# A change to a kernel

A Trainium2 kernel in raw Bass. Each change is traced through the code before it is run; then its result is given, and at the end why.

## The inputs

From the reference program:

~~~python
D_MODEL = 1024
BATCH = 1
SEQ = 128
DEPTH = 1
DEC_BATCH = 1
DEC_SEQ = 1024
PAST_LEN = 128
GRID_W = 64
ML_HEADS = 4
ML_DK = 128
ML_DV = 128
ML_WIDTH = ML_HEADS * ML_DV
HG_HEADS = 4
HG_DK = 128
HG_DV = 128
HG_WIDTH = HG_HEADS * HG_DV
AT_HEADS = 8
AT_KV_HEADS = 2
AT_GROUP = AT_HEADS // AT_KV_HEADS
AT_HD = 64
AT_WIDTH = AT_HEADS * AT_HD
N_BRANCH = 3
BRANCH_W = ML_WIDTH
FFN_HIDDEN = -(-8 * D_MODEL // (3 * 256)) * 256
CHUNK = 64
Q_BLOCK = 128
ROPE_THETA = 10000.0
EPS = 1e-6
IN_SIZES = (ML_HEADS * ML_DK, ML_HEADS * ML_DK, ML_WIDTH, ML_WIDTH, 2 * 2 * ML_HEADS,
            HG_HEADS * HG_DK, 2 * HG_HEADS * HG_DK, HG_WIDTH, HG_WIDTH,
            AT_HEADS * AT_HD, AT_KV_HEADS * AT_HD, AT_KV_HEADS * AT_HD, N_BRANCH * D_MODEL)
IN_COLS = 2 * ML_HEADS * ML_DK + 2 * ML_WIDTH + 4 * ML_HEADS + 3 * HG_HEADS * HG_DK + 2 * HG_WIDTH + (AT_HEADS + 2 * AT_KV_HEADS) * AT_HD + N_BRANCH * D_MODEL
~~~

The reference program's inputs, by name, type and shape:

~~~text
x_prompt: float32 [1, 128, 1024]
x_sample: float32 [1, 1024, 1024]
c: float32 [1, 1024]
cache_k: float32 [1, 1, 128, 2, 64]
cache_v: float32 [1, 1, 128, 2, 64]
state_ml_C: float32 [1, 1, 2, 4, 128, 128]
state_ml_n: float32 [1, 1, 2, 4, 128]
state_ml_m: float32 [1, 1, 2, 4]
state_hg_S: float32 [1, 1, 2, 4, 128, 128]
c_ctx: float32 [1024]
w_ada: float32 [1, 1024, 6144]
b_ada: float32 [1, 6144]
norm1_g: float32 [1, 1024]
norm2_g: float32 [1, 1024]
w_in: float32 [1, 1024, 8464]
ml_gate_b: float32 [1, 2, 2, 4]
ml_norm_g: float32 [1, 512]
hg_lb_logits: float32 [1, 2, 512]
hg_norm_g: float32 [1, 512]
q_norm_g: float32 [1, 64]
k_norm_g: float32 [1, 64]
w_branch: float32 [1, 3, 512, 1024]
w_out: float32 [1, 1024, 1024]
w_ffn_in: float32 [1, 1024, 5632]
w_ffn_out: float32 [1, 2816, 1024]
final_g: float32 [1024]
~~~

## The kernel

This version passes the check below. Parts that the changes do not touch are left out, as marked.

~~~python
from contextlib import ExitStack
import concourse.bass as bass
import numpy as np
from concourse import mybir
F32 = mybir.dt.float32
F32R = mybir.dt.float32r
I32 = mybir.dt.int32
BF16 = mybir.dt.bfloat16
ALU = mybir.AluOpType
ACT = mybir.ActivationFunctionType
AX = mybir.AxisListType
P = 128
D = 1024
KD = D // P
CTX, LAT = 128, 1024
T = CTX + LAT
NT = T // P
# ... lines 18 to 40 left out
GR = 32 + 4
# ... lines 42 to 92 left out
def columns(v, link, g, cols, n, done, lo=0, hi=KD):
    b0 = 24 * n
    cols = cols.rearrange("p (t v) -> p t v", v=2)
    shift, scale = slice(lo, hi), slice(KD + lo, KD + hi)
    wide = lambda x: x.unsqueeze(2).broadcast_to([P, hi - lo, 2])
    link(v.tensor_tensor(g.mcol[:, scale, :], cols[:, scale, :], wide(g.vcol[:, b0 + KD + lo:b0 + KD + hi]), ALU.add))
    link(v.tensor_scalar(g.mcol[:, scale, :], g.mcol[:, scale, :], 1.0, None, ALU.add))
    link(v.tensor_tensor(g.mod[:, 2 * n, lo:hi, :], g.mcol[:, scale, :], wide(g.vcol[:, 48 + 8 * n + lo:48 + 8 * n + hi]), ALU.mult))
    v.tensor_tensor(g.mod[:, 2 * n + 1, lo:hi, :], cols[:, shift, :], wide(g.vcol[:, b0 + lo:b0 + hi]), ALU.add).then_inc(done, 1)
def front(nc, g):
    io, ps = g.io, g.ps
# ... lines 104 to 108 left out
    with Phase(nc, "prj") as ph:
# ... lines 110 to 115 left out
        with nc.sbuf_tensor("prj_wf", [P, 16 * D], F32) as wide_f:
# ... lines 117 to 119 left out
        late = [wide_f[:, 8 * D + 4 * D * n:8 * D + 4 * D * n + 4 * D] for n in range(2)]
# ... lines 121 to 128 left out
        bias, m0 = ph.sb("bias", [GR, 2]), ph.sb("m0", [GR, 1])
# ... lines 130 to 133 left out
        KH = KD // 2
        SPLITS = ([(0, k) for k in range(KH)] + [(1, k) for k in range(KH)] + [(2, 0)]
                  + [(0, k) for k in range(KH, KD)] + [(1, k) for k in range(KH, KD)] + [(2, k) for k in range(1, KD)])
# ... lines 137 to 139 left out
        TS = KH * HT
        BL = 512
        LOW, HIGH = slice(0, KH), slice(KH, KD)
        rows_k = lambda x: x.rearrange("p (k n) -> p k n", n=HT)
        part = lambda ks, a: [x[:, ks, HT * a:HT * a + HT] for x in g.h]
        raw_t = {"t1": rows_k(both[:, 0:TS]), "t2": rows_k(g.scratch[:, 0:TS]), "t3": rows_k(wide_f[:, 0:TS]),
                 "t4": rows_k(wide_f[:, 2 * TS:3 * TS])}
# ... lines 147 to 160 left out
        sums = [wide_f[:, 15 * D + BL * n:15 * D + BL * n + BL] for n in range(2)]
# ... lines 162 to 177 left out
        xs_done, turned, turn_ev, h_full, h_split = (ph.sem(n) for n in ("xs_done", "turned", "turn_ev", "h_full", "h_split"))
# ... lines 179 to 213 left out
        def _(sp):
# ... lines 215 to 244 left out
            sp.dma_start(bias[:], io["ml_gate_b"]).then_inc(gin, 16)
            with nc.allow_non_contiguous_dma(reason="one column"):
                sp.dma_start(m0[:], io["ml_m0"]).then_inc(gin, 16)
            for b in range(1, TB):
                if b == 3:
                    sp.wait_ge(turned, 24)
# ... lines 251 to 306 left out
        def _(gp):
# ... lines 308 to 319 left out
            gp.wait_ge(turned, 24)
# ... lines 321 to 325 left out
        def _(pe):
            def turn(n):
# ... lines 328 to 331 left out
                if gi_ == 2:
# ... lines 333 to 335 left out
                    else:
                        pe.wait_ge(h_full, nth(2, k - 2))
# ... lines 338 to 343 left out
                mm.then_inc(turned, 1)
# ... lines 345 to 418 left out
            for k in range(KH):
                gate_step(0, k, (0,))
            ada_product(2)
            for k in range(KH):
# ... lines 423 to 428 left out
            for k in range(KH, KD):
                gate_step(0, k, (0,))
            for k in range(KH, KD):
# ... lines 432 to 463 left out
            for f in range(NFQ):
                for n, name in enumerate(ORDER):
# ... lines 466 to 472 left out
                    for q, (lo_, hi_) in enumerate(Q):
# ... lines 474 to 477 left out
                        for k in range(KH):
                            mm = three_passes(pe, ps[:, BANK[n][q], 0:hi_ - lo_], [x[:, k * P:k * P + P] for x in weight_of(f, n)],
                                              [x[:, lo_:hi_] for x in token_rows(name, k)],
                                              k == 0 and n not in CONTINUES, k == KH - 1, n in CONTINUES)
# ... lines 482 to 489 left out
        def _(act):
# ... lines 491 to 494 left out
            def keep_turn(n):
                t0, nt = GROUPS[n // KD]
                act.wait_ge(turned, n + 1)
                act.activation(full[:, n % KD, t0 * P:(t0 + nt) * P], ps[:, n % 4, 0:nt * P], ACT.Copy).then_inc(turn_ev, 1)
            def modulate(n, k):
                t0, nt = GROUPS[n]
                at, who = slice(t0 * P, (t0 + nt) * P), min(n, 1)
# ... lines 502 to 505 left out
                else:
                    act.wait_ge(turned, 2 * KD + k + 1)
                    x = ps[:, 4 + k % 2, 0:nt * P]
                act.activation(full[:, k, at], x, ACT.Identity,
                               bias=g.mod[:, 1, k, who:who + 1], scale=g.mod[:, 0, k, who:who + 1]).then_inc(h_full, 1)
# ... lines 511 to 569 left out
            for n in range(2):
                for k in range(KH):
# ... lines 572 to 578 left out
            for n in range(2):
                for k in range(KH, KD):
# ... lines 581 to 590 left out
            for b in range(1, TB):
                if b not in BLOCKS:
                    hi(b + 1)
                for i in range(NT):
# ... lines 595 to 603 left out
                    if b == 1 and i == 7:
                        act.wait_ge(absd, 1)
                        act.activation(cum, cum, ACT.Exp, scale=-1.0).then_inc(lns, 1)
                        act.wait_ge(lns, 1)
                        act.activation(cum, cum, ACT.Ln, bias=1.0).then_inc(lns, 1)
# ... lines 609 to 646 left out
        def _(v):
# ... lines 648 to 655 left out
            def scale(n):
# ... lines 657 to 660 left out
            def split(n, k):
                t0, nt = GROUPS[n]
                at = slice(t0 * P, (t0 + nt) * P)
                v.wait_ge(h_full, nth(n, k))
# ... lines 665 to 678 left out
            def gates():
                for j in range(6):
                    ty, at = j % 2, slice(j // 2 * TH, j // 2 * TH + TH)
                    v.wait_ge(g_mm, j + 1)
                    v.tensor_scalar((gi, gf)[ty][:, at], ps[0:GR, 6 + ty, 0:TH], bias[:, ty:ty + 1], None, ALU.add).then_inc(g_taken, 1)
# ... lines 684 to 732 left out
            scale(0)
            scale(1)
# ... lines 735 to 738 left out
            columns(v, link, g, COLS, 0, mod_done, 0, KH)
            for n in range(2):
                for k in range(KH):
                    split(n, k)
            mod_row(2)
            scale(2)
# ... lines 745 to 747 left out
            columns(v, link, g, COLS, 0, mod_done, KH, KD)
            for n in range(2):
                for k in range(KH, KD):
# ... lines 751 to 770 left out
            def difference(name, a, b, more=()):
                to = raw_t[name]
                counted(v.tensor_tensor(to, a, b, ALU.subtract))
                for x, op in more:
                    counted(v.tensor_tensor(to, to, x, op))
# ... lines 776 to 784 left out
            v.wait_ge(turned, 24)
# ... lines 786 to 793 left out
            for n, to in enumerate((raw_t["t4"],)):
                counted(v.tensor_tensor(to, b21[0], plain(high_t["t2"]), ALU.subtract))
                counted(v.tensor_tensor(to, to, plain(low_t["t2"]), ALU.subtract))
                counted(v.tensor_tensor(to, to, b21[1], ALU.add))
# ... lines 798 to 904 left out
class Fill:
    def __init__(self, nc, hs, g, rows):
        sb = lambda name, shape, dt=F32: hs.enter_context(nc.sbuf_tensor(f"fill_{name}", shape, dt))
        with nc.sbuf_tensor("fill_rows", [98, 512], F32) as g.grow:
            pass
        third = sb("st2", [P, 512])
        with nc.sbuf_tensor("fill_xt", [P, NT, D], F32) as g.xt:
            pass
        with nc.sbuf_tensor("fill_scratch", [P, 6 * KD * P + 2 * TH], F32) as g.scratch:
            pass
        with nc.sbuf_tensor("fill_scratchr", [P, 6 * KD * P + 2 * TH], F32R) as g.scratchr:
# ... lines 916 to 930 left out
    def _next(self, who, n, most):
        lo = self.at[who]
        self.at[who] = min(lo + n, most)
        return range(lo, self.at[who])
# ... lines 935 to 997 left out
def mlstm(nc, g):
    io, ps = g.io, g.ps
    V1 = DK + 1
    SC, TR, CA, CB, YT, CT = range(6)
    OUT = (4, 0, 4)
    with Phase(nc, "mls") as ph:
# ... lines 1004 to 1092 left out
        def _(pe):
# ... lines 1094 to 1118 left out
            def out(h, n):
# ... lines 1120 to 1122 left out
                for d in range(2):
                    for j in range(3):
                        t = 3 * n + j
                        c = slice(t * P, t * P + P)
                        to = ps[:, OUT[n] + d, j * V1:j * V1 + V1]
                        mm = pe.matmul(to, ub[s][:, d, c], va[s][:, t, :], start=True, stop=t == 0)
                        if t:
                            mm = pe.matmul(to, wsb[:, d, c], st[:, d, t, :], start=False, stop=True)
# ... lines 1131 to 1174 left out
        def _(act):
# ... lines 1176 to 1186 left out
            def decay(h, n):
# ... lines 1188 to 1190 left out
                for d in range(2):
                    for j in range(3):
                        t = 3 * n + j
                        x = ub[s][:, d, t * P:t * P + P]
                        ins = act.activation(x, x, ACT.Exp, bias=acol[:, t, d:d + 1])
                    ins.then_inc(sem["dx"], 1)
            def work(h):
# ... lines 1198 to 1213 left out
                act.activation(ms[:], ss[:], ACT.Copy, bias=EPS, scale=1.0 / DK).then_inc(sem["ms"], 1)
# ... lines 1215 to 1222 left out
                act.activation(yt[:].rearrange("p (a n) -> p a n", a=3), ps[:, CA:CA + 3, 0:TH], ACT.Copy,
                               scale=gn[s][:, 0:1]).then_inc(sem["yte"], 1)
# ... lines 1225 to 1236 left out
        def _(v):
            link = Chain(v, sem["dve"])
            QS = DK ** -0.5
# ... lines 1240 to 1316 left out
def hgrn(nc, g):
    io, ps = g.io, g.ps
    LEVELS = 8
    OUT = (4, 5, 6)
    with Phase(nc, "hgr") as ph:
# ... lines 1322 to 1520 left out
        def _(act):
            def retain(h):
# ... lines 1523 to 1525 left out
                act.activation(kp[:], hf[:], ACT.Sigmoid, scale=-1.0).then_inc(sem["gates"], 1)
                act.activation(tot[0][:], hf[:], ACT.Sigmoid).then_inc(sem["gates"], 1)
            def work(h):
                s = h % 2
                fill.store(act, 5)
                for d in range(2):
                    act.wait_ge(sem["lmm"], 16 * h + 12 + d + 1)
                    kb, qb = far_order(d)
                    for half_ in range(2):
                        at, to = 64 * half_ + 32 * kb, 64 * half_ + 32 * qb
                        ins = act.activation(am[at:at + 32, :, to:to + 32],
# ... lines 1537 to 1539 left out
                for d in range(2):
                    act.wait_ge(sem["lmm"], 16 * h + 14 + d + 1)
                    kb, qb = far_order(d)
                    rows, to = slice(64 * kb, 64 * kb + 64), slice(64 * qb, 64 * qb + 64)
                    act.activation(am[rows, 0:5, to], ps[rows, 2 + 2 * d, 0:320].rearrange("p (t c) -> p t c", c=64), ACT.Copy)
                    act.activation(am[rows, 5:NT, to], ps[rows, 3 + 2 * d, 0:256].rearrange("p (t c) -> p t c", c=64),
# ... lines 1546 to 1560 left out
                for n in range(3):
# ... lines 1562 to 1564 left out
                    act.activation(ms[:, 3 * n:3 * n + 3], ss[:, 3 * n:3 * n + 3], ACT.Copy, bias=EPS, scale=1.0 / DK
# ... lines 1566 to 1569 left out
                for n in range(3):
                    ins = act.activation(yt[:, n * TH:n * TH + TH], ps[:, OUT[n], 0:TH], ACT.Copy, scale=gn[s][:, 0:1])
# ... lines 1572 to 1680 left out
def attention(nc, g):
    io, ps = g.io, g.ps
# ... lines 1683 to 1686 left out
    QS = HD ** -0.5
    fill = g.fill
    with Phase(nc, "att") as ph:
# ... lines 1690 to 1944 left out
        def _(act):
# ... lines 1946 to 1983 left out
            for c in range(AH):
                act.activation(prc[:, c * P:c * P + P], ps[:, 4 + c // G, c % G * P:c % G * P + P], ACT.Exp,
                               bias=mxc[:, c:c + 1], scale=QS).then_inc(sem["cex"], 1)
# ... lines 1987 to 2004 left out
            def group(i, kv, more):
# ... lines 2006 to 2008 left out
                for j in range(NT):
                    act.wait_ge(sem["s2"], 9 * n + j + 1)
                    act.wait_ge(sem["pv"], 9 * n + j + 1)
                    act.activation(pt[j % 3][:], ps[:, ST + j % 3, :], ACT.Exp, scale=QS).then_inc(sem["ex"], 1)
# ... lines 2013 to 2182 left out
def branch_tile(pe, ps, t, ws, y, banks=None, thirds=range(3)):
# ... lines 2184 to 2192 left out
def tail(nc, g):
    io, ps = g.io, g.ps
    KB, NB = 4, 3
    KH = KD // 2
    BL = 512
    with Phase(nc, "tail") as ph:
        wide = g.zb[:, 0:8 * T].rearrange("p (k t) -> p k t", t=T)
        wide_f = g.zf[:, 0:8 * T].rearrange("p (k t) -> p k t", t=T)
# ... lines 2201 to 2216 left out
        hm = [x.rearrange("p (k n) -> p k n", k=KD) for x in (free[:, 4 * D:5 * D], g.hole[:])]
        halves = lambda x, ks, a: x.rearrange("p k (v a n) -> p k v a n", a=2, n=64)[:, ks, :, a, :]
        LOW, HIGH = slice(0, KH), slice(KH, KD)
# ... lines 2220 to 2223 left out
        full = {n: halves((wide_f, g.xf[:])[at], ks, a) for n, (at, ks, a) in PLACE.items()}
# ... lines 2225 to 2227 left out
        blocks = [spare[:, KH * HT * n:KH * HT * n + KH * HT] for n in range(4)]
        blocks += [flat_wt[:, KH * HT * n:KH * HT * n + KH * HT] for n in range(2)]
        high = {n: x.rearrange("p (k v n) -> p k v n", k=KH, n=64) for n, x in zip(LATER, blocks)}
# ... lines 2231 to 2234 left out
        WT0 = 2 * KH * HT
# ... lines 2236 to 2270 left out
        CX = 8
# ... lines 2272 to 2300 left out
        pool, rstd_done, xs_done, turned = (ph.sem(n) for n in ("pool", "rstd_done", "xs_done", "turned"))
        scaled, h_full, b_hi, b_lo, t_sum = (ph.sem(n) for n in ("scaled", "h_full", "b_hi", "b_lo", "t_sum"))
# ... lines 2303 to 2330 left out
        def put_rows(eng, i, at, n):
            r, to = rows_of(i)[n], 64 * (1 - n if i == CX else n)
            eng.wait_ge(y_done, at)
            dst = g.outs["y_prompt"][r:r + 64, :] if i == CX else g.outs["y_sample"][r - CTX:r - CTX + 64, :]
            eng.dma_start(dst, y[i][to:to + 64, :]).then_inc(y_out, 16)
# ... lines 2336 to 2502 left out
                gp.tensor_tensor(s1_buf, second, fourth, ALU.add).then_inc(s_done, 1)
                gp.wait_ge(s_done, 4 * p + 1)
                gp.tensor_tensor(second, first, second, ALU.subtract).then_inc(s_done, 1)
                gp.tensor_tensor(s2_buf, s1_buf, first, ALU.subtract).then_inc(s_done, 1)
                gp.wait_ge(s_done, 4 * p + 3)
                gp.tensor_tensor(s4_buf, third, s2_buf, ALU.subtract).then_inc(s_done, 1)
            combine(0, False)
            with gp.Fori(0, NP - 1) as i:
                combine(i + 1)
            def inverse(i, early, late, n):
                gp.wait_ge(y_sq, late)
                gp.wait_ge(y_mean, early)
                gp.tensor_tensor(ms[:, i:i + 1], ms[:, i:i + 1], sq[:, n:n + 1], ALU.add).then_inc(pool, 1)
                gp.wait_ge(pool, NT + 1 + (1 if i == CX else i - 2 if i >= 4 else i + 6))
                gp.tensor_tensor(rstd[:, i:i + 1], ms[:, i:i + 1], half[:], ALU.pow).then_inc(y_rstd, 1)
            inverse(CX, 1, 2, 2 * CX + 1)
            for r in range(4):
                inverse(4 + r, 6 + r, 11 + r, 2 * (4 + r))
            for r in range(4):
                inverse(r, 2 + r, 15 + r, 2 * r + 1)
        @block.scalar
        def _(act):
            def branch_hi(n, k):
                act.wait_ge(y_in[k], 16)
                act.activation(ys[n][:, k, :], ys[n][:, KB + k, :].bitcast(F32), ACT.Copy).then_inc(y_hi, 1)
            def weight_hi(n, s):
                act.wait_ge(w_in[s], 16)
                act.wait_ge(mm_done, 4 + 4 * s)
                act.activation(w[0][s], raw[s], ACT.Copy).then_inc(w_hi, 1)
            def out_hi(k):
                act.wait_ge(wo_in[k % 4], 16 * (k // 4) + 16)
                act.wait_ge(mm_done, 8 if k < 4 else 12 if k < 6 else 16)
                act.activation(wo[k][0], quarter[k % 4], ACT.Copy).then_inc(wo_hi, 1)
            def merged_hi(k):
                act.wait_ge(summed, k + 1)
                if k == 0:
                    act.wait_ge(mm_done, 8)
                    act.activation(first_hi[1], g.merged[:, 0, D:T], ACT.Copy).then_inc(m_hi, 1)
                    act.activation(first_hi[0], g.merged[:, 0, 0:D], ACT.Copy).then_inc(m_hi, 1)
                    return
                act.wait_ge(mm_done, 16)
                act.activation(h[0][:, k, :], g.merged[:, k, :], ACT.Copy).then_inc(m_hi, 1)
            def gate(m):
                act.wait_ge(bg_in[m % 4], 16 * (m // 4) + 16)
                act.activation(bg[m % 4], bg[m % 4], ACT.Sigmoid).then_inc(bg_sig, 1)
            for n in (1, 2):
                for t in range(8):
                    if t < 4 if n == 1 else t >= 4:
                        gate(place[0, t])
                    gate(place[n, t])
                    if n < 2:
                        if 2 <= t < 6:
                            branch_hi(n + 1, t - 2)
                        if t >= 6:
                            weight_hi(n + 1, t - 6)
                    else:
                        if t < 4:
                            out_hi(t)
                        if t in (5, 6):
                            out_hi(t - 1)
                        if t == 6:
                            merged_hi(0)
            merged_hi(1)
            out_hi(6)
            merged_hi(2)
            out_hi(7)
            for k in range(3, KD):
                merged_hi(k)
            def square(i):
                act.wait_ge(x1_done, i + 1)
                if i:
                    act.wait_ge(squared, i)
                act.activation(xs[i % 2], x1[i % 2], ACT.Square, accum_out=ss[:, i:i + 1]).then_inc(squared, 1)
            def normed(i):
                act.wait_ge(rstd_done, i + 1)
                act.activation(xs[i % 2], x1[i % 2], ACT.Copy, scale=rstd[:, i:i + 1]).then_inc(xs_done, 1)
# ... lines 2579 to 2584 stand in the diff
                act.wait_ge(h_full, 2 * v1)
                act.activation(high[n][:, :, v0:v1, :], full[n][:, :, v0:v1, :], ACT.Copy).then_inc(t_hi, 1)
            def ffn_hi(n, src):
                act.activation(weight_hi_lo[n][0], src, ACT.Copy).then_inc(f_hi, 1)
            def source(n, s):
                return block_of(raw[s], PLAIN[n]) if n in PLAIN else sums[SUM[n]]
            def keep(j, q, at):
                act.wait_ge(mm, at)
                act.activation(u1[q], ps[:, BANK[0][q], 0:width(q)], ACT.Copy).then_inc(kept, 1)
            def gate_silu(j, q, at):
                act.wait_ge(mm, at)
                if not (isinstance(j, int) and j == 0):
                    act.wait_ge(a_done, 4 * j + q - 3)
                act.activation(gs[q], ps[:, BANK[0][q], 0:width(q)], ACT.Silu).then_inc(gate_done, 1)
            def second_silu(j, q, s):
                act.wait_ge(c_done, 2 * j + q + 1)
                act.activation(stage[s][1][:, QS_[q]], stage[s][1][:, QS_[q]], ACT.Silu).then_inc(up_done, 1)
            square(0)
            normed(0)
            square(1)
            normed(1)
            b11_hi(0)
            for i in range(2, NT - 1):
                square(i)
                normed(i)
                if i == 2:
                    b11_hi(1)
                if i == 4:
                    act.wait_ge(f_in[0], 16)
                    ffn_hi(0, block_of(raw[0], A11))
                    for n, at in ((1, 2), (3, 3), (4, 1)):
                        act.wait_ge(f_sum, at)
                        ffn_hi(n, slot_f[n][:, BL:2 * BL])
                b11_hi(i) if i < NT - 2 else None
            act.wait_ge(wo_used, 1)
            later_hi("t2", 0)
            later_hi("b21", 0)
            later_hi("t3", 0)
            act.wait_ge(wo_used, 2)
            ffn_hi(2, block_of(raw[0], A12))
            later_hi("t1", 0)
            b11_hi(NT - 2)
            act.wait_ge(o_mm, NT)
            later_hi("t4", 0)
            act.wait_ge(x_out[1], 16 * 4)
            keep(0, 0, first_index(0, 0))
# ... lines 2631 to 2636 stand in the diff
            gate_silu(0, 0, first_index(2, 0))
            b11_hi(NT - 1)
            for n in LATER[0:3]:
                later_hi(n, 1)
            act.wait_ge(f_in[1], 16)
            keep(0, 1, first_index(0, 1))
            for n in LATER[3:6]:
                later_hi(n, 1)
            gate_silu(0, 1, first_index(2, 1))
            for n in range(6):
                act.wait_ge(mm, first_index(n, 1))
                if n in SUM:
                    act.wait_ge(f_sum, 3 + SUM[n] + 1)
                ffn_hi(n, source(n, 1))
            def step(j, s, more=True):
                second_silu(j - 1, 0, s)
                second_silu(j - 1, 1, s)
                act.wait_ge(f_sum, 4 * j + 3)
                ffn_hi(6, sums[3])
                keep(j, 0, 14 * j + 1)
                keep(j, 1, 14 * j + 2)
                if more:
                    act.wait_ge(f_in[s], 8 * j + 24 - 8 * s)
                for n in range(6):
                    if n == 2:
                        gate_silu(j, 0, 14 * j + 5)
                        gate_silu(j, 1, 14 * j + 6)
                    if more:
                        act.wait_ge(mm, 14 * j + 2 * n + 2)
                        if n in SUM:
                            act.wait_ge(f_sum, 4 * j + 3 + SUM[n] + 1)
                        ffn_hi(n, source(n, s))
            def operand_hi(u):
                n, p = divmod(u, NP)
                e, wide_w, lo = u % 3, D if n < 2 else BL, 0 if n < 2 else 2
                if u >= 3:
                    act.wait_ge(k_mm, u - 2)
                if n < 2:
                    act.wait_ge(row_in[u % 8], 16 * (u // 8) + 16)
                elif sums_of(u):
                    act.wait_ge(t_done, sums_of(u))
                act.activation(o_w[e][0][:, 0:wide_w], raw_weight(u), ACT.Copy).then_inc(k_hi, 1)
                act.wait_ge(k_in[u % 4], loads_of(u))
                act.activation(in_units(a_w[e][0])[:, lo:, :], raw_operand(u)[:, lo:, :], ACT.Copy).then_inc(k_hi, 1)
            def keep_p1(r):
                act.wait_ge(p1_mm, r + 1)
                act.activation(p1[r], ps[:, X[r], :], ACT.Copy).then_inc(p1_kept, 1)
            def square_y(i, h, at, n, early=0):
                act.wait_ge(added, at)
                if n > 1:
                    act.wait_ge(y_sq, n - 1)
                act.activation(junk, y[i][:, BL * h:BL * h + BL], ACT.Square, scale=1.0 / 32.0,
                               accum_out=sq[:, 2 * i + h:2 * i + h + 1]).then_inc(y_sq, 1)
                if early:
                    act.wait_ge(y_sq, n)
                    act.activation(ms[:, i:i + 1], sq[:, 2 * i + h:2 * i + h + 1], ACT.Copy, bias=EPS).then_inc(y_mean, 1)
            with act.Fori(0, 10) as i:
                for s in range(2):
                    step(2 * i + 1 + s, s)
            step(L, 0, False)
            act.wait_ge(f_lo, 7 * L + 7)
            act.wait_ge(mm, 14 * L + 10)
            operand_hi(0)
            operand_hi(1)
            second_silu(L, 0, 1)
            second_silu(L, 1, 1)
            act.wait_ge(mm, 14 * NH)
            for u in range(2, NU):
                operand_hi(u)
                if u == NP + 1:
                    act.wait_ge(s_done, 4 * NP)
                    act.wait_ge(a_out[1], 32 * NP)
                    for r in range(4):
                        keep_p1(r)
                if u == 26:
                    square_y(CX, 0, 1, 1, 1)
# ... lines 2713 to 2727 left out
        def _(v):
# ... lines 2729 to 2749 left out
            for n in (1, 2):
                for t in range(8):
# ... lines 2752 to 2766 left out
                    to, by = (x.rearrange("p (a n) -> p a n", a=3) for x in (into if n == 1 and t >= 4 else part[t % 2], bg[m % 4]))
                    if n == 1 and t == 2:
                        v.tensor_tensor(to[:, 0:2], ps[:, APART[0]:APART[0] + 2, 0:TH], by[:, 0:2], ALU.mult)
                        v.tensor_tensor(to[:, 2], ps[:, APART[2], 0:TH], by[:, 2], ALU.mult).then_inc(taken, 1)
                    else:
                        v.tensor_tensor(to, ps[:, 3 * (t % 2):3 * (t % 2) + 3, 0:TH], by, ALU.mult).then_inc(taken, 1)
# ... lines 2773 to 2798 left out
            def residual(i):
                who = min(i, 1)
                v.wait_ge(o_mm, i + 1)
                if i >= 2:
                    v.wait_ge(turned, i - 1)
                v.tensor_tensor(xs[i % 2].rearrange("p (a n) -> p a n", a=2), ps[:, 2 * (i % 2):2 * (i % 2) + 2, :],
                                g1[:, who, :].rearrange("p (a n) -> p a n", a=2), ALU.mult).then_inc(gated, 1)
# ... lines 2806 to 2808 left out
            def modulated(i):
                def by(c, ks):
                    who = min(i, 1)
                    return g.mod[:, c, ks, who:who + 1].broadcast_to([P, ks.stop - ks.start, P])
                if i >= 2:
                    v.wait_ge(b_lo, i - 1)
                v.wait_ge(turned, i + 1)
                x = hm[i % 2]
                v.tensor_tensor(x, ps[:, 4 + 2 * (i % 2):6 + 2 * (i % 2), :].rearrange("p a (k n) -> p (a k) n", n=P),
                                by(2, slice(0, KD)), ALU.mult).then_inc(scaled, 1)
                v.wait_ge(scaled, i + 1)
                v.tensor_tensor(wide_f[:, HIGH, i * P:i * P + P], x[:, HIGH, :], by(3, HIGH), ALU.add).then_inc(h_full, 1)
                v.tensor_tensor(x[:, LOW, :], x[:, LOW, :], by(3, LOW), ALU.add).then_inc(h_full, 1)
            def differences(i):
                x = hm[i % 2]
                at = lambda n: full[n][:, :, i, :]
                v.wait_ge(h_full, 2 * i + 2)
                v.tensor_tensor(at("t1"), x[:, LOW, 64:P], x[:, LOW, 0:64], ALU.subtract).then_inc(t_sum, 1)
                v.tensor_tensor(at("t3"), at("b22"), x[:, LOW, 64:P], ALU.subtract).then_inc(t_sum, 1)
                v.wait_ge(t_sum, 4 * i + 1)
                v.tensor_tensor(at("t2"), at("b22"), at("t1"), ALU.subtract).then_inc(t_sum, 1)
                v.wait_ge(t_sum, 4 * i + 3)
                v.tensor_tensor(at("t4"), at("b21"), at("t2"), ALU.subtract).then_inc(t_sum, 1)
            def b11_lo(i):
                v.wait_ge(b_hi, i + 1)
                v.tensor_tensor(low["b11"][:, :, i, :], hm[i % 2][:, LOW, 0:64], high["b11"][:, :, i, :].bitcast(F32),
                                ALU.subtract).then_inc(b_lo, 1)
# ... lines 2836 to 2848 left out
                v.tensor_tensor(sums[2], block_of(r, A11), block_of(r, A21), ALU.subtract)
                v.wait_ge(f_sum, at + 1)
                v.tensor_tensor(sums[1], sums[0], block_of(r, A11), ALU.subtract).then_inc(f_sum, 2)
                v.wait_ge(f_sum, at + 3)
                v.tensor_tensor(sums[3], block_of(r, A12), sums[1], ALU.subtract).then_inc(f_sum, 1)
            def first_sum(j, q, at):
                v.wait_ge(mm, at)
                v.wait_ge(kept, 2 * j + q + 1)
                v.tensor_tensor(u1[q], u1[q], ps[:, BANK[1][q], 0:width(q)], ALU.add).then_inc(u1_done, 1)
            def second_sum(j, q, at):
                v.wait_ge(mm, at)
                v.wait_ge(u1_done, 2 * j + q + 1)
                v.tensor_tensor(u2[q], u1[q], ps[:, BANK[3][q], 0:width(q)], ALU.add).then_inc(u2_done, 1)
            def up_second(j, q, at):
                v.wait_ge(mm, at)
                v.wait_ge(u2_done, 2 * j + q + 1)
                v.tensor_tensor(u2[q], u2[q], ps[:, BANK[4][q], 0:width(q)], ALU.add).then_inc(v_done, 1)
            def up_first(j, q, at, s):
                x = stage[s][0][:, QS_[q]]
                v.wait_ge(mm, at)
                v.tensor_tensor(x, u1[q], ps[:, BANK[3][q], 0:width(q)], ALU.add).then_inc(x_done, 1)
                v.wait_ge(x_done, 2 * j + q + 1)
                v.wait_ge(gate_done, 2 * j + q + 1)
                v.tensor_tensor(x, x, gs[q], ALU.mult).then_inc(a_done, 1)
            def gate_second(j, q, at, s):
                v.wait_ge(mm, at)
                v.tensor_tensor(stage[s][1][:, QS_[q]], u1[q], ps[:, BANK[4][q], 0:width(q)], ALU.add).then_inc(c_done, 1)
            def second_product(j, q, s):
                x = stage[s][1][:, QS_[q]]
                v.wait_ge(up_done, 2 * j + q + 1)
                v.wait_ge(v_done, 2 * j + q + 1)
                v.tensor_tensor(x, x, u2[q], ALU.mult).then_inc(a_done, 1)
            def weights_first():
                r = raw[0]
                v.wait_ge(f_in[0], 16)
                v.tensor_tensor(slot_f[4][:, BL:2 * BL], block_of(r, A21), block_of(r, A22), ALU.add).then_inc(f_sum, 1)
                v.wait_ge(f_sum, 1)
                v.tensor_tensor(slot_f[1][:, BL:2 * BL], slot_f[4][:, BL:2 * BL], block_of(r, A11), ALU.subtract).then_inc(f_sum, 1)
                v.tensor_tensor(slot_f[3][:, BL:2 * BL], block_of(r, A11), block_of(r, A21), ALU.subtract).then_inc(f_sum, 1)
                v.wait_ge(f_sum, 3)
                ffn_lo(0, block_of(r, A11), 1)
                for n, at in ((1, 2), (3, 3), (4, 4)):
                    ffn_lo(n, slot_f[n][:, BL:2 * BL], at)
            residual(0)
            residual(1)
            modulated(0)
            differences(0)
            b11_lo(0)
            residual(2)
            modulated(1)
            differences(1)
            b11_lo(1)
            for i in range(2, NT - 2):
                modulated(i)
                differences(i)
                b11_lo(i)
                residual(i + 1)
                if i == 3:
                    weights_first()
            later_lo("t2", 0)
            later_lo("b21", 0)
            modulated(NT - 2)
            ffn_lo(2, block_of(raw[0], A12), 5)
            residual(NT - 1)
            later_lo("t3", 0)
            later_lo("t1", 0)
            differences(NT - 2)
            ffn_lo(5, block_of(raw[0], A22), 6)
            v.wait_ge(turned, NT - 1)
            v.tensor_tensor(s4_first, block_of(raw[0], A12), weight_hi_lo[1][0].bitcast(F32), ALU.subtract).then_inc(s4_done, 1)
            later_lo("t4", 0)
            v.wait_ge(s4_done, 1)
            v.tensor_tensor(s4_first, s4_first, weight_hi_lo[1][1].bitcast(F32), ALU.subtract).then_inc(s4_done, 1)
            first_sum(0, 0, first_index(1, 0))
            second_sum(0, 0, first_index(3, 0))
            ffn_lo(6, s4_first, 7)
# ... lines 2925 to 2931 stand in the diff
            up_first(0, 0, first_index(5, 0), 0)
            later_lo("t2", 1)
            later_lo("b21", 1)
            gate_second(0, 0, first_index(6, 0), 0)
            later_lo("t3", 1)
            first_sum(0, 1, first_index(1, 1))
            later_lo("t1", 1)
            second_sum(0, 1, first_index(3, 1))
            later_lo("t4", 1)
            later_lo("b22", 1)
            up_second(0, 1, first_index(4, 1))
            v.wait_ge(f_in[1], 16)
            weight_sums(1, 3)
            ffn_lo(0, source(0, 1), 8)
            ffn_lo(1, source(1, 1), 9)
            ffn_lo(2, source(2, 1), 10)
            ffn_lo(3, source(3, 1), 11)
            up_first(0, 1, first_index(5, 1), 0)
            ffn_lo(4, source(4, 1), 12)
            gate_second(0, 1, first_index(6, 1), 0)
            ffn_lo(5, source(5, 1), 13)
            def operand_lo(u):
                n = u // NP
                e, wide_w, lo = u % 3, D if n < 2 else BL, 0 if n < 2 else 2
                v.wait_ge(k_hi, 2 * u + 1)
                v.tensor_tensor(o_w[e][1][:, 0:wide_w], raw_weight(u), o_w[e][0][:, 0:wide_w].bitcast(F32), ALU.subtract).then_inc(k_lo, 1)
                v.wait_ge(k_hi, 2 * u + 2)
                if u == 1:
                    v.wait_ge(mm, 14 * L + 12)
                v.tensor_tensor(in_units(a_w[e][1])[:, lo:, :], raw_operand(u)[:, lo:, :], in_units(a_w[e][0])[:, lo:, :].bitcast(F32),
                                ALU.subtract).then_inc(k_lo, 1)
            def gate_in(i, h, src, by, at, n, bank=True):
                v.tensor_tensor(tmp, src, by[:, BL * h:BL * h + BL], ALU.mult).then_inc(took if bank else scaled_y, 1)
                v.wait_ge(took if bank else scaled_y, at)
                part = y[i][:, BL * h:BL * h + BL]
                v.tensor_tensor(part, part, tmp, ALU.add).then_inc(added, 1)
                v.wait_ge(added, n)
            def norm(i, at):
                v.wait_ge(y_rstd, at)
                v.scalar_tensor_tensor(out=y[i], in0=y[i], scalar=rstd[:, i:i + 1], in1=fg,
                                       op0=ALU.mult, op1=ALU.mult).then_inc(y_done, 1)
            def step(j, s, more=True):
                second_product(j - 1, 0, s)
                second_product(j - 1, 1, s)
                ffn_lo(6, sums[3], 7 * j + 7)
                if more:
                    v.wait_ge(f_lo, 7 * j + 7)
                    v.wait_ge(f_in[s], 8 * j + 24 - 8 * s)
                    weight_sums(s, 4 * j + 3)
                lo = lambda n: ffn_lo(n, source(n, s), 7 * j + 8 + n) if more else None
                first_sum(j, 0, 14 * j + 3)
                lo(0)
                first_sum(j, 1, 14 * j + 4)
                lo(1)
                second_sum(j, 0, 14 * j + 7)
                lo(2)
                second_sum(j, 1, 14 * j + 8)
                lo(3)
                up_second(j, 0, 14 * j + 9)
                up_second(j, 1, 14 * j + 10)
                lo(4)
                if not more:
                    operand_lo(0)
                if s:
                    v.wait_ge(s_done, 2 * j)
                v.wait_ge(a_out[1 - s], 16 * j - 16 * (1 - s))
                up_first(j, 0, 14 * j + 11, 1 - s)
                up_first(j, 1, 14 * j + 12, 1 - s)
                lo(5)
                if not more:
                    operand_lo(1)
                gate_second(j, 0, 14 * j + 13, 1 - s)
                gate_second(j, 1, 14 * j + 14, 1 - s)
            with v.Fori(0, 10) as i:
                for s in range(2):
# ... lines 3007 to 3077 left out
                gate_in(r, 1, ps[:, Y[r], :], g2, 23 + r, 23 + r)
            last(0)
            last(1)
            norm(0, 6)
            last(2)
            last(3)
            norm(1, 7)
            norm(2, 8)
            norm(3, 9)
        @block.tensor
        def _(pe):
            for m in range(16):
                n, t, s = 1 + m // 8, m % 8, m % 8 // 4
                if n == 2 and t == 0:
                    pe.wait_ge(y_lo, KB)
                if n == 2 and t % 4 == 0:
                    pe.wait_ge(w_lo, s + 1)
                if m == 0:
                    pe.sem_inc(mm_done, 1)
                    continue
                if m == 2:
                    branch_tile(pe, ps, t, [x[s] for x in w], ys[n], APART, range(2))
                    pe.wait_ge(taken, place[1, 0] + 1)
                    branch_tile(pe, ps, t, [x[s] for x in w], ys[n], APART, range(2, 3)).then_inc(mm_done, 1)
                    continue
                if m > 2:
                    pe.wait_ge(taken, place[1 + (m - 2) // 8, (m - 2) % 8] + 1)
                branch_tile(pe, ps, t, [x[s] for x in w], ys[n]).then_inc(mm_done, 1)
            def turn(i):
                pe.wait_ge(xs_done, i + 1)
                if i >= 2:
                    pe.wait_ge(scaled, i - 1)
                for k in range(KD):
                    ins = pe.transpose(ps[:, 4 + 2 * (i % 2) + k // 4, k % 4 * P:k % 4 * P + P], xs[i % 2][:, k * P:k * P + P],
                                       g.ident[:])
                ins.then_inc(turned, 1)
            def out(i, k):
                for n in range(2):
                    ins = three_passes(pe, ps[:, 2 * (i % 2) + n, :], [x[:, k, i * P:i * P + P] for x in h] if k else
                                       [first_tile(i), h[1][:, 0, i * P:i * P + P]],
                                       [x[:, 512 * n:512 * n + 512] for x in wo[k]], k == 0, k == KD - 1)
                if k == KD - 1:
                    ins.then_inc(o_mm, 1)
                if i == NT - 1 and k in (3, 5):
                    ins.then_inc(wo_used, 1)
            pe.wait_ge(taken, place[2, 6] + 1)
            for k in range(KD):
                pe.wait_ge(m_lo, k + 1)
                pe.wait_ge(wo_lo, k + 1)
                out(0, k)
                if k == 0:
                    pe.wait_ge(taken, 8 * NB)
                out(1, k)
            for i in range(2, NT):
                pe.wait_ge(gated, i - 1)
                for k in range(KD):
                    out(i, k)
                    if (i, k) in TURNS:
                        turn(TURNS[i, k])
            def product(n, q):
                v0, v1 = Q[q]
                name = ORDER[n]
                ws = [x.rearrange("p (k n) -> p k n", k=KH) for x in weight_hi_lo[n]]
                for k in range(KH):
                    ins = three_passes(pe, ps[:, BANK[n][q], 0:width(q)], [x[:, k, :] for x in ws],
                                       [x[:, k, v0:v1, :] for x in (high[name], low[name])],
                                       k == 0 and n not in CONTINUES, k == KH - 1, n in CONTINUES)
                ins.then_inc(mm, 1)
            FREED = {0: gate_done, 1: u1_done, 3: x_done, 4: c_done}
            READY = {2: kept, 5: u2_done, 6: v_done}
            for q in range(2):
                for n in range(7):
                    pe.wait_ge(f_lo, FIRST_LO[n])
                    if n == 0:
                        pe.wait_ge(b_lo, Q[q][1])
                        pe.wait_ge(gated, NT - 1 + q)
                    else:
                        pe.wait_ge(t_lo, 6 * q + LATER.index(ORDER[n]) + 1)
                    if n in (3, 4):
                        pe.wait_ge(scaled, NT - 1 + q)
                    if n in READY:
                        pe.wait_ge(READY[n], q + 1)
                    product(n, q)
                    if q == 0 and n == 3:
                        turn(NT - 1)
            def step(j):
                for n in range(7):
                    pe.wait_ge(f_lo, 7 * j + n + 1)
                    for q in range(2):
                        if n in READY:
                            pe.wait_ge(READY[n], 2 * j + q + 1)
                        else:
                            pe.wait_ge(FREED[n], 2 * j + q - 1)
                        product(n, q)
            with pe.Fori(0, 10) as i:
                for s in range(2):
                    step(2 * i + 1 + s)
            step(L)
            def rows(u, r, start=False, stop=False, onto=False, bank=None, cols=0):
                e, lo = u % 3, 128 + 128 * r
                return three_passes(pe, ps[:, PRODUCTS[u // NP][1][r] if bank is None else bank, :],
                                    [x[:, lo:lo + P] for x in a_w[e]], [x[:, cols:cols + BL] for x in o_w[e]],
                                    start, stop, onto)
            def context(u):
                for c in range(2):
                    ins = rows(u, -1, u == 0, u == 2 * NP - 1, False, 6 + c, BL * c)
                return ins
            FREE_X = {1: (p1_kept, 1), 2: None, 3: (took, 3), 4: (took, 7), 5: (took, 11), 6: (took, 15)}
            def unit(u):
                n, p = divmod(u, NP)
                onto = PRODUCTS[n][2]
                pe.wait_ge(k_lo, 2 * u + 2)
                if u == 0:
                    pe.wait_ge(gate_done, 2 * NH)
                    pe.wait_ge(u1_done, 2 * NH)
                if n == 1:
                    ins = context(u)
                    if p == NP - 1:
                        ins.then_inc(ctx_mm, 1)
                for r in range(4):
                    if p == 0 and FREE_X.get(n):
                        sem, at = FREE_X[n]
                        pe.wait_ge(sem, at + r)
                    if u == 2 * NP and r >= 2:
                        pe.wait_ge(took, r - 1)
                    ins = rows(u, r, p == 0 and not onto, p == NP - 1, onto)
                    if u == NP - 1:
                        ins.then_inc(p1_mm, 1)
                if n == 0:
                    if u == 0:
                        pe.wait_ge(x_done, 2 * NH)
                        pe.wait_ge(c_done, 2 * NH - 1)
                    ins = context(u)
                ins.then_inc(k_mm, 1)
            for u in range(NU - 3):
                unit(u)
            for r in range(4):
                for u in range(NU - 3, NU):
                    if r == 0:
                        pe.wait_ge(k_lo, 2 * u + 2)
                    ins = rows(u, r, False, u == NU - 1, True)
                ins.then_inc(last_mm, 1)
OUTS = [("y_prompt", [CTX, D]), ("y_sample", [LAT, D]), ("k", [CTX, KV * HD]), ("v", [CTX, KV * HD]),
        ("ml_s", [2, HEADS * P, DK + 1]), ("ml_m", [HEADS, 2]), ("hg_s", [2, HEADS * P, DK])]
def build(nc, io, outs):
    with ExitStack() as stack:
        g = Core()
        g.io, g.outs = io, outs
        dram = lambda name, shape: nc.dram_tensor(name, shape, F32).ap()
        g.gate_rows = dram("gate_rows", [2, 2 * D])
        g.tok_dram = dram("tok_dram", [T, TW])
        g.feat_dram = dram("feat_dram", [10 * HALF, T])
        g.bg_dram = dram("bg_dram", [NBG * HALF, T])
        g.gate_dram = dram("gate_dram", [HEADS, 10, T])
        g.decay_dram = dram("decay_dram", [HEADS, 2, NT])
        g.y_dram = dram("y_dram", [3 * 4 * P, T])
        g.x1_dram = dram("x1_dram", [T, D])
        g.b0_dram = dram("b0_dram", [KD * P, T])
        g.a_dram = dram("a_dram", [7 * NP * P, HT])
        g.part_dram = nc.dram_tensor("part_dram", [2, P, KD // 2, HT], F32).ap()
        sb = lambda n, s, d=F32: stack.enter_context(nc.sbuf_tensor(n, s, d))
        g.ps = stack.enter_context(nc.psum_tensor("ps", [P, 8, 512], F32))
        g.ident = sb("ident", [P, P])
        g.mod = sb("mod", [P, 4, KD, 2])
# ... lines 3242 to 3247 left out
        with ExitStack() as hs:
            with nc.sbuf_tensor("hx", [P, 2 * KD * T], F32) as g.hx:
# ... lines 3250 to 3255 left out
        with nc.sbuf_tensor("yf", [P, NT, D], F32) as g.yf:
            pass
        g.ys0 = sb("ys0", [P, KD, T], F32R)
        with nc.sbuf_tensor("wtf", [P, 4, UNIT], F32) as g.wtf:
# ... lines 3260 to 3262 left out
        with nc.sbuf_tensor("wraw", [P, 2 * UNIT], F32) as g.wraw:
# ... lines 3264 to 3266 left out
        with nc.sbuf_tensor("merged", [P, KD, T], F32) as g.merged:
            pass
        g.mergedr = sb("mergedr", [P, KD * T], F32R)
        with nc.sbuf_tensor("xf", [P, KD, T], F32) as g.xf:
            pass
        g.xb = sb("xb", [P, KD, T], F32R)
        with nc.sbuf_tensor("zf", [P, 9 * T + D], F32) as g.zf:
# ... lines 3274 to 3361 left out
~~~

## The check

Each version is built for the chip and then run in the instruction-level simulator with its race detector on. The run must end, and the outputs must be finite and agree with the reference within bounds. A version can fail by a data race, a semaphore race, a deadlock, NaN or inf, wrong values, a read of memory that it has not written, or a refusal by the build. The simulator fills memory that was never written with NaN and refuses most reads of bytes that still belong to an earlier tile.

## Change 1, to the kernel above

~~~diff
--- before.py
+++ after.py
@@ -2579,6 +2579,17 @@
             def b11_hi(i):
                 act.wait_ge(h_full, 2 * i + 2)
                 act.activation(high["b11"][:, :, i, :], hm[i % 2][:, LOW, 0:64], ACT.Copy).then_inc(b_hi, 1)
+            def modulated(i):
+                who = min(i, 1)
+                act.wait_ge(turned, i + 1)
+                act.wait_ge(h_full, 2 * i)
+                act.wait_ge(t_sum, 4 * i - 4)
+                act.wait_ge(b_lo, i - 1)
+                for k in range(KD):
+                    to = hm[i % 2][:, k, :] if k < KH else wide_f[:, k, i * P:i * P + P]
+                    ins = act.activation(to, ps[:, 4 + 2 * (i % 2) + k // 4, k % 4 * P:k % 4 * P + P], ACT.Identity,
+                                         bias=g.mod[:, 3, k, who:who + 1], scale=g.mod[:, 2, k, who:who + 1])
+                ins.then_inc(h_full, 2)
             def later_hi(n, q):
                 v0, v1 = Q[q]
                 act.wait_ge(t_sum, 4 * v1)
@@ -2631,6 +2642,7 @@
             square(NT - 1)
             ffn_hi(5, block_of(raw[0], A22))
             normed(NT - 1)
+            modulated(NT - 1)
             act.wait_ge(s4_done, 2)
             ffn_hi(6, s4_first)
             later_hi("b22", 0)
@@ -2925,7 +2937,6 @@
             up_second(0, 0, first_index(4, 0))
             later_lo("b22", 0)
             b11_lo(NT - 2)
-            modulated(NT - 1)
             differences(NT - 1)
             b11_lo(NT - 1)
             v.wait_ge(x_out[0], 16 * 5)
~~~

### Trace

1. The hunks.
 - Hunk 1 defines an ACT `modulated(i)`. It waits on `turned`, `h_full`, `t_sum` and `b_lo`, reads PSUM banks 4 to 7 and `g.mod`, and writes `hm[i % 2]` and `wide_f`. It adds 2 to `h_full`.
 - Hunk 2 calls it on ACT for NT-1 = 8, after `normed(NT - 1)` and before `act.wait_ge(s4_done, 2)`.
 - Hunk 3 removes the Vector call `modulated(NT - 1)`, between `b11_lo(NT - 2)` and `differences(NT - 1)`.
 - NT is 1152/128 = 9.

2. Values at i = 8. `who` = 1. PSUM banks are 4 + 0 + k // 4, so 4 and 5, with columns k % 4 * 128. `turn(8)` writes exactly these. k < 4 goes to `hm[0][:, k, :]`, and k = 4..7 to `wide_f[:, k, 1024:1152]`. The Vector version computed x * mod[2] + mod[3], and Identity with scale mod[2] and bias mod[3] is the same formula. Each scale and bias is a [128, 1] fp32 column, and ScalarE may read PSUM. The operands are legal.

3. Are the ACT waits reachable?
 - `h_full` >= 16: Vector `modulated(0)` to `modulated(7)` add 2 each, giving 16.
 - `t_sum` >= 28: `differences(0)` to `differences(6)` give 28.
 - `b_lo` >= 7: `b11_lo(0)` to `b11_lo(6)` give 7.
 - `turned` >= 9: `turn(8)` runs on PE after `product(3, 0)`. It needs `xs_done` 9, which comes from `normed(8)` just before on ACT, and `scaled` >= 7, which Vector has supplied.
 
 `product(3, 0)` waits for `scaled` >= 8, given by Vector `modulated(7)`. Could PE need an ACT instruction queued behind the new call? The next ones are `ffn_hi(6, s4_first)` and `later_hi("b22", 0)`. Vector waits `second_sum(0, 0, first_index(3, 0))` before its own `ffn_lo(6, ...)` and `later_lo("b22", 0)`, so product 3 did not depend on those two. No cycle forms here.

4. Is `hm[0]` free? Its last user is tile 6: `differences(6)` reads it (`t_sum` 28), as does `b11_lo(6)` (`b_lo` 7), which itself waited for `b_hi` 7 from `b11_hi(6)`. Tile 7 uses `hm[1]`. Closed. Earlier contents of `wide_f[:, 4:8, 1024:1152]` belong partly to omitted lines, so that region is not settled here.

5. Do consumers see the new data? `differences(8)` waits `v.wait_ge(h_full, 2 * i + 2)` = 18, reached only by 16 + 2. The add sits on the last of eight activations; the Trainium skill's PSUM page calls the ScalarE queue strict FIFO, and the increment fires on completion of its own instruction. `b11_hi(8)` and `later_hi(n, 1)` wait for 18 as well. No fault is found here.

6. What else did the removed block signal? The Vector body has `...by(2, slice(0, KD)), ALU.mult).then_inc(scaled, 1)` and then two `h_full` increments. The ACT body replaces the `h_full` part with `ins.then_inc(h_full, 2)`, but never increments `scaled`. Does anybody wait for the ninth count?
 - `v.wait_ge(scaled, i + 1)` went with the block.
 - `turn(i)` asks at most `scaled` >= 7.
 - The PE loop has `if n in (3, 4): pe.wait_ge(scaled, NT - 1 + q)`: 8 for q = 0 and 9 for q = 1.

7. Counting `scaled` by hand: calls for i = 0, 1, then 2..6 in the loop, then NT - 2 = 7. That is 8 increments. The old call for 8 supplied the ninth, matching the constant NT - 1 + 1 = 9. No printed line supplies another; `gate_in` uses the separate `scaled_y`. Omitted lines are untouched by the diff, and the `scaled` constants fit one count per tile.

8. Forward run. PE finishes q = 0, n = 0..6, then q = 1, n = 0, 1, 2. At n = 3 it stands at `scaled` >= 9 with the value 8. `product(3, 1)` never issues. Vector reaches `second_sum(0, 1, first_index(3, 1))` and waits on `mm` for ever. ACT may go on to `act.wait_ge(mm, first_index(n, 1))` for a later product and stops. Nothing behind these waits can raise `scaled`. The Trainium skill's hang page names unsatisfiable semaphore waits as a kernel-level hang.

9. Could a race come before that? The ACT read of banks 4 and 5 starts after `turned` 9. The `scaled` guard protects the turn banks from products 3 and 4, and for q = 1 it now blocks PE rather than letting it through. Products 4 and 5 of q = 0 may overlap the ACT reads, but `BANK` is left out; the q = 0 guard required only tile 7 (banks 6 and 7) to be released. Products 5 and 6 could already overlap the Vector read of tile 8 behind `turned` 9. No printed line shows a conflict.

10. Ranking: the missing ninth `scaled` increment stops PE on every schedule. A conflict in the omitted `wide_f` or `BANK` layout is only possible. The forecast is a hang at the first q = 1 wait for `scaled` 9.

Verdict before the run: it deadlocks (chance of passing: 3 in 100).

### Result

The version deadlocked.

~~~text
DeadlockException: Deadlock detected!
simulate(): machine quiescent with 35 timeline(s) still parked — deadlock:
  core 0 I-14293: parked on SemWait { wait: SyncWait { sync_type: semaphore, id: 165, ant_name: Some("tail_a_done"), wait_mode: sem_ge_imm, wait_value: Some(2), wait_reg: None }, receive_overhead_ns: 0 }
  core 0 I-14780: parked on SemWait { wait: SyncWait { sync_type: semaphore, id: 165, ant_name: Some("tail_a_done"), wait_mode: sem_ge_imm, wait_value: Some(8), wait_reg: None }, receive_overhead_ns: 35 }
  core 0 I-15112: parked on SemWait { wait: SyncWait { sync_type: semaphore, id: 154, ant_name: Some("tail_f_sum"), wait_mode: sem_ge_imm, wait_value: Some(5), wait_reg: None }, receive_overhead_ns: 8 }
  core 0 I-16172: parked on SemWait { wait: SyncWait { sync_type: semaphore, id: 156, ant_name: Some("tail_mm"), wait_mode: sem_ge_imm, wait_value: Some(11), wait_reg: None }, receive_overhead_ns: 11 }
  core 0 I-18400: parked on SemWait { wait: SyncWait { sync_type: semaphore, id: 142, ant_name: Some("tail_scaled"), wait_mode: sem_ge_imm, wait_value: Some(9), wait_reg: None }, receive_overhead_ns: 29 }
[cut]
~~~

## Trying a fix

Steps 6 to 8 found this fault: I-18400 is the PE wait for `tail_scaled` 9 with only 8 increments supplied. The `tail_mm` 11 wait lies behind it, and the message is cut. A repair must order products 3 and 4 of q = 1 behind the ACT reads; `h_full` 18 signals them.

~~~diff
--- before.py
+++ after.py
@@ -3166,5 +3166,5 @@
                         pe.wait_ge(t_lo, 6 * q + LATER.index(ORDER[n]) + 1)
                     if n in (3, 4):
-                        pe.wait_ge(scaled, NT - 1 + q)
+                        pe.wait_ge(h_full if q else scaled, 2 * NT if q else NT - 1)
                     if n in READY:
                         pe.wait_ge(READY[n], q + 1)
~~~

Eight Vector calls give `h_full` 16, and the last ACT activation adds 2 after all reads of banks 4 and 5, so 18 is reachable and guards exactly what `scaled` 9 guarded. The q = 0 waits stay at 8. The remaining risks are a left-out wait for `scaled` 9, or a conflict in the left-out `BANK` and `wide_f` layouts that the deadlock hid. Both look unlikely, since the printed waits order the same accesses. Chance of passing: 86 in 100.

The patched version passed the check.

The run confirms that a wait for `h_full` 18 at q = 1 ends the deadlock and lets the check pass with the move to ACT intact; the patched version was not run on a chip. No left-out wait for the ninth `scaled` count showed itself. The patch cures the fault and gives up no part of the change. A ninth `scaled` increment from ACT, after its last read, would be another place to mend.

## Why change 1 failed

The rule is in the code: a wait for at least a count needs increments that add up to it. Before the change, the ninth came from the Vector `modulated` for tile 8, on the instruction that read the PSUM banks, so it both let PE on and protected that read. A chip would hang too, since the Trainium skill's hang page lists unsatisfiable semaphore waits as a cause; not run there.

The trace in hindsight. The forecast was right. Steps 6 to 8 decided it.

Step 8 likely misplaces ACT: "ACT may go on to `act.wait_ge(mm, first_index(n, 1))` for a later product and stops." The message prints a `tail_f_sum` wait for 5, likely ACT's `f_sum` wait in that same loop. Those sums come from `weight_sums(1, 3)`, which Vector has not reached.

Steps 4 and 9 left the layouts of `wide_f` and `BANK` open because lines are omitted. The deadlock does not settle them; the patched version, with the same moved reads and writes, met no reported race in the simulator.

To carry over. When a block moves to another engine, list every semaphore the old body raised, including those between its instructions, and recount each remaining wait on them.
